# A change to a kernel

A Trainium2 kernel in raw Bass. Each change is traced through the code before it is run; then its result is given, and at the end why.

## The inputs

From the reference program:

~~~python
D_MODEL = 1024
BATCH = 1
SEQ = 512
DEPTH = 1
LRU_WIDTH = 1024
LRU_BLOCKS = 16
LRU_BLOCK_W = LRU_WIDTH // LRU_BLOCKS
CONV_WIDTH = 4
LRU_C = 8.0
HEAD_DIM = 64
N_Q_HEADS = 16
N_KV_HEADS = 4
Q_PER_KV = N_Q_HEADS // N_KV_HEADS
ATTN_WIDTH = N_Q_HEADS * HEAD_DIM
KV_WIDTH = N_KV_HEADS * HEAD_DIM
WINDOW = 128
BLOCK = 128
ROPE_THETA = 10000.0
D_FF = 2816
MACARON_SCALE = 0.5
NORM_EPS = 1e-6
MASK_VALUE = -1e30
IN_WIDTH = 2 * LRU_WIDTH + ATTN_WIDTH + 2 * KV_WIDTH + 2 * D_MODEL
IN_SPLITS = (
    LRU_WIDTH,
    2 * LRU_WIDTH,
    2 * LRU_WIDTH + ATTN_WIDTH,
    2 * LRU_WIDTH + ATTN_WIDTH + KV_WIDTH,
    2 * LRU_WIDTH + ATTN_WIDTH + 2 * KV_WIDTH,
    2 * LRU_WIDTH + ATTN_WIDTH + 2 * KV_WIDTH + D_MODEL,
)
DEPTH_2 = 2
GRID_W = 64
CTX_LEN = 256
N_EVEN = (DEPTH_2 + 1) // 2
N_ODD = DEPTH_2 // 2
EPS = 1e-6
FOURIER_GROUPS = 4
FOURIER_GROUP_DIM = 128
FOURIER_WIDTH = FOURIER_GROUPS * FOURIER_GROUP_DIM
CONV_GROUPS = 4
CONV_WIDTH_2 = 512
CONV_K = 3
def setup_inputs(seed=0):
    out = dict(first_inputs(seed))
    for name, value in second_inputs(seed + 1).items():
        if name != "x":
            out[name + "_2"] = value
    return out
def setup_inputs(seed=0):
    import zlib
    import numpy as np
    out = dict(_drawn_inputs(seed))
    spreads = {}
    factors = {'lru_b_a': 8.0,
     'lru_b_x': 8.0,
     'attn_sinks': 4.373,
     'ffn2_post_g': 2.977,
     'ctx_2': 4.66,
     'b_mod_2': 4.467,
     'norm_mix_g_2': 6.726,
     'norm_ffn_g_2': 35.295,
     'q_norm_g_2': 64.0,
     'k_norm_g_2': 64.0,
     'sink_logit_2': 8.0,
     'b_router_g_2': 64.0,
     'b_router_e_2': 64.0}
    for name, (base, spread) in spreads.items():
        noise = np.random.default_rng([zlib.crc32(name.encode()), seed]).standard_normal(out[name].shape)
        drawn = base * np.exp(spread * noise) if base else spread * noise
        out[name] = __import__('jax').numpy.asarray(drawn.astype(out[name].dtype))
    for name, factor in factors.items():
        out[name] = (out[name] * factor).astype(out[name].dtype)
    return out
~~~

## The kernel

This version passes the check below. Parts that the changes do not touch are left out, as marked.

~~~python
from contextlib import ExitStack
import numpy as np
import concourse.bass as bass
from concourse import mybir
F32 = mybir.dt.float32
F32R = mybir.dt.float32r
I32 = mybir.dt.int32
U32 = mybir.dt.uint32
ACT = mybir.ActivationFunctionType
ALU = mybir.AluOpType
AX = mybir.AxisListType
P = 128
D = 1024
KT = D // P
S = 512
C = 256
SC = S + C
FF = 2816
FT = FF // P
HD = 64
# ... lines 21 to 23 left out
NE = 32
NG = 4
EF = 512
MB = 64
NBMAX = -(-2 * SC // MB) + NE
TABW = NBMAX + 1
# ... lines 30 to 47 left out
LT = S // P
# ... lines 49 to 52 left out
MOD_TILES = 6 * D // P
MOD_SPLIT, MOD_SWITCH = 2 * MOD_TILES - 15, 3
MOD_OF = {1: [2 * t for t in range(MOD_SPLIT)],
# ... lines 56 to 60 left out
def dense_plan():
    rounds, loads, plan, at = 1, 0, {}, {"w": 0, "d": 0}
    for name, chunks, n in DENSE:
        kind = "d" if name.startswith("down") else "w"
        plan[name] = (rounds, loads, at[kind])
        rounds, loads = rounds + n, loads + chunks // 2
# ... lines 67 to 72 left out
CONSTS = [("ident", 128), ("ones", 128), ("swap1", 128), ("swap2", 128), ("headsum", 128), ("before", 128),
          ("mask1", 256), ("mask2", 384), ("eps", 1), ("half", 1), ("gdesc", NG), ("edesc", NE), ("head", 4 * P), ("of_head", 32), ("tri_lt", NE), ("tri_le", NE), ("count", max(TABW, MB)), ("spread", MB), ("tok", 2 * TT), ("thr", 16)]
# ... lines 75 to 84 left out
def program(nc, d):
    ctx = ExitStack()
    with ctx:
        def sb(name, shape, dt=F32):
            return ctx.enter_context(nc.sbuf_tensor(name, shape, dt))
        def sem(name):
            return ctx.enter_context(nc.semaphore(name))
# ... lines 92 to 102 left out
        w_low = [sb(f"w_low{s}", [P, SLOT], F32R) for s in range(2)]
        u_split = sb("u_split", [P, KT * SC], F32R)
        u_high = u_split[:, 0:KT * S].rearrange("p (k t) -> p k t", k=KT)
        u_low = sb("u_low", [P, KT, S], F32R)
        w_high = sb("w_high", [P, 2, PIECE], F32R)
        act_high = sb("act_high", [P, FT, S], F32R)
        act_low = sb("act_low", [P, FT, S], F32R)
        sb("big_rest", [P, BIG - 2 * FT * S])
        tabs_split = sb("tabs_split", [P, 4, S], F32R)
        cxt = cxt_s[:, :].rearrange("p (k t) -> p k t", k=KT)
        lat = sb("lat", [P, KT, S])
        vecs = sb("vecs", [P, VEC_N])
        consts = sb("consts", [P, CONST_N])
        mod = sb("mod", [P, 2, 6, KT, 2])
        amod = sb("amod", [P, 2, 2, 2, KT])
        half_g = sb("half_g", [P, 2, KT])
        lam8 = sb("lam8", [P, 8, KT])
        small = sb("small", [P, 96])
        rs = sb("rs", [P, SC])
        tmp = sb("tmp", [P, 4, S])
# ... lines 123 to 200 left out
        sq_out = part(m0_at + 2 * D, [KT, S])
        assert att2 <= FT * S and KT * SC <= ring_at[0]
        h_high, h_low = flat[1][:, 0:KT * SC].rearrange("p (k t) -> p k t", k=KT), u2_low
        wslot = [part(2048 * c, [2048]) for c in range(6)]
        wside = [v[:, 0:2048] for v in slot] + [ar_f[:, c * 2048:(c + 1) * 2048] for c in range(2)] + \
            [v[:, :, :].rearrange("p a t -> p (a t)") for v in (tabs, tmp)]
        m0 = 6 * 2048
        xg = part(m0, [D])
        xT = part(m0 + D, [KT, MB])
        hsil = part(m0 + D + EF, [EF])
        hmul = part(m0 + 2 * D, [EF])
        hT = part(m0 + 2 * D + EF, [EF // P, MB])
        ysb = part(m0 + 2 * D + EF + 256, [EF])
        scal = part(m0 + 3 * D + 256, [12, TT])
# ... lines 215 to 221 stand in the diff
        rt = third_at + 2 * D
        lg = part(rt, [TT, ROUTE])
        lgT = part(m0 + D, [SC])
        ge = part(rt + 216, [TT, NG])
        gsel = part(rt + 240, [TT, NG])
# ... lines 227 to 236 left out
        cmpb = part(rt + 2096, [TABW + 1])
        col = part(rt + 2096 + TABW + 1, [8])
        pos_f = part(rt + 2200, [2, 2, TT])
        place = part(rt + 2200 + 4 * TT, [2, TT])
        at_place = part(m0 + D, [2 * TT, P])
        in_block = part(m0 + D + 2 * TT * P, [2 * TT, TABW])
# ... lines 243 to 251 stand in the diff
        loaded, vecs_loaded, x_loaded = sem("loaded"), sem("vecs_loaded"), [sem(f"x_loaded{n}") for n in range(4)]
        small_loaded, dft_loaded = sem("small_loaded"), sem("dft_loaded")
        wload = [sem(f"wload{s}") for s in range(2)]
        full = [sem(f"full{j}") for j in range(4)]
        free = [sem(f"free{j}") for j in range(4)]
        phase_done = sem("phase_done")
        mod_load = [sem(f"mod_load{h}") for h in range(2)]
        mod_done, crow_loaded, crow_ready, tabs_loaded = (sem(n) for n in ("mod_done", "crow_loaded", "crow_ready", "tabs_loaded"))
        an_ready, lat_ready, vh_ready, v_ready = (sem(n) for n in ("an_ready", "lat_ready", "vh_ready", "v_ready"))
        sqk_ready, pair_ready, pair_summed = (sem(n) for n in ("sqk_ready", "pair_ready", "pair_summed"))
        sqd_ready, acc_ready = (sem(n) for n in ("sqd_ready", "acc_ready"))
        silu_ready, scaled_ready = sem("silu_ready"), sem("scaled_ready")
        sq_ready, ssum_ready, std_ready, u_ready = (sem(n) for n in ("sq_ready", "ssum_ready", "std_ready", "u_ready"))
        cond_ready, cxt_loaded, csq_ready = sem("cond_ready"), sem("cxt_loaded"), sem("csq_ready")
        wh_ready, wh_used, wl_ready = sem("wh_ready"), sem("wh_used"), sem("wl_ready")
        mh_ready, mu_ready, mx_ready = (sem(n) for n in ("mh_ready", "mu_ready", "mx_ready"))
        un_ready, ah_ready, act_ready = (sem(n) for n in ("un_ready", "ah_ready", "act_ready"))
        xc_ready, roped = sem("xc_ready"), sem("roped")
        lin_full, lin_free = sem("lin_full"), sem("lin_free")
        gx_ready, decay_ready, msq_ready, mult_ready = (sem(n) for n in ("gx_ready", "decay_ready", "msq_ready", "mult_ready"))
        rcol_full, rcol_ready = sem("rcol_full"), sem("rcol_ready")
        gate_ready = sem("gate_ready")
        rope_full, rope_free = sem("rope_full"), sem("rope_free")
        qsq_ready, qsum_full, qstd_ready, qn_ready = (sem(n) for n in ("qsq_ready", "qsum_full", "qstd_ready", "qn_ready"))
        qrec_ready, qspread_full = sem("qrec_ready"), sem("qspread_full")
        s_full, s_evac, max_ready = (sem(n) for n in ("s_full", "s_evac", "max_ready"))
        exp_ready, t_full, t_evac = (sem(n) for n in ("exp_ready", "t_full", "t_evac"))
        rec_ready, rec_full, rec_copied, o_full, o_evac = (sem(n) for n in ("rec_ready", "rec_full", "rec_copied", "o_full", "o_evac"))
        ac_full, ac_ready, dft_full = (sem(n) for n in ("ac_full", "ac_ready", "dft_full"))
        mrg_ready = sem("mrg_ready")
        routing = {n: sem(n) for n in ("lg_full", "lg_copied", "exps_in", "exps", "routed", "route_sums", "expert", "table",
                                       "xt_tr", "xt_cp", "xt_out", "y_last", "got0", "got1", "sum_ready", "sum_tr", "sum_read")}
        moe = [routing | {n: sem(f"{n}_{l}") for n in
# ... lines 285 to 303 stand in the diff
            return (len(ROUTED) + 2 * TT) * l + ROUTED.index(step) + 1
        def placed(l, n):
            return (len(ROUTED) + 2 * TT) * l + len(ROUTED) + n
        def route_sum(l, step):
            return len(ROUTE_SUMS) * l + ROUTE_SUMS.index(step) + 1
# ... lines 309 to 319 left out
        HALVES = [slice(h * PIECE, (h + 1) * PIECE) for h in range(2)]
# ... lines 321 to 326 left out
        def unit(second, U):
            n, kv, i = U // 8, U // 4 % 2, U % 4
            lo, hi = max(n - 1, 0), (min(n + 1, LT - 1) if second else n) + 1
            return 4 * kv + i, n, kv, lo, hi, (lo - n + 1) * P, hi - lo + (2 if second else 0)
# ... lines 331 to 364 left out
        @block.sync
        def _(sp):
# ... lines 367 to 372 left out
            def stream(name, its, first=0):
                r0, l0, c0 = plan[name]
                with sp.Fori(first, its) as i:
                    for s in range(2):
                        sp.wait_ge(full[2 * s + 1], r0 + i)
                        sp.dma_start(slot[s][:, 0:CHUNK],
                                     d["w"][bass.ds(c0 + 2 * i + s, 1)].rearrange("a p n -> (a p) n")).then_inc(wload[s], 16)
            def stream_down(name):
                r0, l0, c0 = plan[name]
                with sp.Fori(0, 2) as i:
                    for t in range(4):
# ... lines 384 to 388 left out
                        sp.dma_start(slot[s][:, :],
                                     d["wd"][bass.ds(c0 + 4 * i + t, 1)].rearrange("a p n -> (a p) n")).then_inc(wload[s], 16)
            def stream_paired(name, its):
                r0, l0, c0 = plan[name]
                with sp.Fori(0, its) as i:
                    for s in range(2):
# ... lines 395 to 397 left out
                        sp.dma_start(slot[s][:, 0:CHUNK],
                                     d["w"][bass.ds(c0 + 2 * i + s, 1)].rearrange("a p n -> (a p) n")).then_inc(wload[s], 16)
            def stream_experts(l):
                q = moe[l]
                w1 = d["w1"].rearrange("l e (p h k) f -> (l e) h p k f", h=2, p=P)
                w3 = d["w3"].rearrange("l e (p h k) f -> (l e) h p k f", h=2, p=P)
                w2 = d["w2"].rearrange("l e (p h k) f -> (l e) h p k f", h=2, p=P)
                ORDER = (0, 2, 1, 3, 4, 5)
# ... lines 406 to 412 stand in the diff
                        sp.wait_ge([mdone[l][0], q["gate_full"], mdone[l][1], q["up_full"], q["w2_done"], q["w2_done"]][c], done)
                        load(c, e, n)
                if l == 0:
                    sp.wait_ge(xc_ready, 2 * KT + 4)
                    for c in ORDER[3:]:
# ... lines 418 to 426 left out
                else:
                    sp.wait_ge(o_full, 2 * (UNITS // 4))
                    for c in ORDER:
                        load(c, 0)
                    sp.wait_ge(o_evac, 2 * (UNITS // 4))
                    for c in (4, 5):
                        load(c, 1, 1)
                    sp.wait_ge(full[3], R_WO + 2)
# ... lines 435 to 448 stand in the diff
                for c in ORDER[:3]:
                    load(c, e2, 2)
                sp.wait_ge(q["xt_out"], 16 * (TT * l + TILES_OF[l]))
                load(ORDER[3], e2, 2)
                sp.wait_ge(q["table"], l + 1)
                sp.wait_ge(q["gathered"], 16)
                for c in ORDER[4:]:
# ... lines 456 to 465 stand in the diff
            stream("gu2", 11)
            stream_down("down2")
            stream_paired("even_in", 4)
            stream_paired("even_out", 2)
            stream_experts(0)
# ... lines 471 to 480 left out
        @block.tensor
        def _(pe):
            phase = Phase(pe)
            norms = [0]
            def split_products(out, piece, low, high, ready, first, last, free_piece=True, low_ready=None):
                n = len(high)
                for k in range(n):
                    if ready:
                        ready(k)
                    for part_of, flag in ((high, first and k == 0), (low, False)):
# ... lines 491 to 495 left out
                for k in range(n):
                    mm = nc.tensor.matmul(out, piece[1][k], high[k], start=False, stop=(last and k == n - 1))
# ... lines 498 to 500 left out
            def pair_sum(J, pair):
                if J == 0 and pair == 0:
                    pe.wait_ge(loaded, 16)
                pe.wait_ge(pair_ready, KT // 2 * J + pair + 1)
                mm = nc.tensor.matmul(bank[4][:, :], ones, sq[:, 2 * (pair % 2), :], start=(pair == 0), stop=(pair == KT // 2 - 1))
                mm.then_inc(pair_summed if pair < KT // 2 - 1 else ssum_ready, 1)
            def opening(J, r0, w0, piece):
# ... lines 508 to 512 left out
                for k in range(KT):
                    pe.wait_ge(v_ready, KT * J + k + 1)
                    last = k == KT - 1
                    for j in range(3):
# ... lines 517 to 519 left out
                        if last:
                            mm.then_inc(wh_used, 1)
                        if j < 2:
                            mm = nc.tensor.matmul(bank[j][:, :], wl[k], uh[k], start=False, stop=last)
                            if last:
# ... lines 525 to 533 left out
            def gate_up(n, J):
                r0, _, _ = plan[f"gu{n}"]
# ... lines 536 to 546 left out
                with pe.Fori(1, GU_ROUNDS) as i:
                    for j in range(4):
                        tile(j, w0 + j + 1 + i * 4, r0 + i)
            def split_round(name, i, w0, parts, ready, rings=ffn_ring, js=range(4)):
                r0, _, _ = plan[name]
# ... lines 552 to 557 left out
            def split_dense(name, its, w0, parts, ready, rings=ffn_ring):
                with pe.Fori(0, its) as i:
                    split_round(name, i, w0, parts, ready, rings)
            def down(n):
                r0, _, _ = plan[f"down{n}"]
                w0 = PIECES_BEFORE[n]
                with pe.Fori(0, 2) as i:
# ... lines 565 to 583 left out
            def both_opening(w0, r0, ring, high, low0):
# ... lines 585 to 587 left out
                for k in range(KT):
                    pe.wait_ge(mu_ready, low0 + k + 1)
                    at, first, last = slice(k * P, (k + 1) * P), k == 0, k == KT - 1
                    for h in range(2):
                        for st, a, n in STREAMS:
                            nc.tensor.matmul(bank[2 * h + st][:, 0:n], ring(h)[:, at], u2_low[:, k, a:a + n], start=first, stop=False)
                            mm = nc.tensor.matmul(bank[2 * h + st][:, 0:n], ring(h)[:, at], high[:, k, a:a + n], start=False, stop=False)
                        if last:
                            mm.then_inc(wh_used, 1)
                        for st, a, n in STREAMS:
                            mm = nc.tensor.matmul(bank[2 * h + st][:, 0:n], w_low[0][:, HALVES[h]][:, at], high[:, k, a:a + n],
                                                  start=False, stop=last)
                            if last:
# ... lines 601 to 629 left out
            def att_scores(second, U):
                x, n, kv, lo, hi, _, per = unit(second, U)
# ... lines 632 to 634 left out
                for s in range(2):
                    h = slice(64 * s, 64 * s + 64)
                    mm = nc.tensor.matmul(bank[2 + s][:, 0:(hi - lo) * P], q[h, x, n * P:(n + 1) * P], k[h, kv, lo * P:hi * P],
# ... lines 638 to 670 left out
            def att_values(second, G, part=0, parts=1):
                U = 4 * G + 3
                x, n, kv, lo, hi, _, per = unit(second, U)
# ... lines 674 to 679 left out
                for y in range(part * per // parts, (part + 1) * per // parts):
                    tile = lo + y if y < hi - lo else LT + y - (hi - lo)
# ... lines 682 to 686 left out
            def moe_layer(l):
# ... lines 688 to 699 left out
                def rows(t):
# ... lines 701 to 705 left out
                for t in range(EARLY_ROWS):
                    rows(t)
# ... lines 708 to 712 left out
                nc.tensor.matmul(bank[3][:, 0:nt * NE], const("before"), flat_both, start=True, stop=False)
# ... lines 714 to 720 left out
                nc.tensor.matmul(bank[7][0:2, TABW:TABW + 2], nbb[0:NE, 0:2], ones[0:NE, 0:2], start=True, stop=True).then_inc(q["route_sums"], 1)
                for t in range(EARLY_ROWS, nt):
                    rows(t)
                for n in range(2 * nt):
                    pe.wait_ge(q["routed"], placed(l, n + 1))
                    mm = nc.tensor.matmul(bank[2][:, 0:TABW], at_place[:, n, :], in_block[:, n, :], start=(n == 0), stop=(n == 2 * nt - 1))
                    if n == 0:
                        nc.tensor.matmul(bank[6][0:2, 64:64 + TABW], ones[0:NE, 0:2], cmpb[0:NE, 0:TABW], start=True,
# ... lines 729 to 773 stand in the diff
                    pe.wait_ge(q["h_ready"], b + 1)
                    nc.tensor.matmul(bank[6][:, 0:MB], hmul[hi, 0:EF:EF // P], ident[hi, hi], start=True, stop=True)
                    for k in range(1, EF // P):
# ... lines 777 to 794 stand in the diff
                    out = bank[4][:, t * P:(t + 1) * P] if t < LT else bank[5][:, (t - LT) * P:(t - LT + 1) * P]
                    for k in range(KT):
                        mm = nc.tensor.matmul(out, ones, u2[:, k, t * P:(t + 1) * P], start=(k == 0), stop=(k == KT - 1))
                    if t == TT - 1:
                        mm.then_inc(ssum_ready, 1)
# ... lines 800 to 838 left out
            def mixer_free(t):
                held = t - 4 if t < GA + 2 or t >= OUT1 + 2 else t - 2
                pe.wait_ge(free[held % 4], done(held))
                if t in (OUT1 + 2, OUT1 + 3):
                    pe.wait_ge(s_evac, UNITS)
            def mixer_tile(t, lo, hi, ready=None):
# ... lines 845 to 848 left out
                for n in range(2 * KT):
# ... lines 850 to 854 left out
                    mm = nc.tensor.matmul(out, wh[n // 2], (lo, hi)[n % 2][n // 2], start=(n == 0), stop=False)
                mm.then_inc(wh_used, 1)
                pe.wait_ge(wl_ready, W_MIX + t + 1)
                for k in range(KT):
# ... lines 859 to 861 left out
                    mm = nc.tensor.matmul(out, wl[k], hi[k], start=False, stop=(k == KT - 1))
# ... lines 863 to 924 left out
            with pe.Fori(1, 4) as i:
# ... lines 926 to 948 left out
            for p in range(KT):
                s = p // 2 % 2
                pe.wait_ge(wl_ready, W_EO + p + 1)
                weights = tiles_of(out_ring(p), KT), tiles_of(w_low[s][:, HALVES[p % 2]], KT)
                for st, a, n in ((0, 0, S), (1, S, C)):
                    j = 2 * (p % 2) + st
                    pe.wait_ge(free[j], R_EO + p // 2)
                    split_products(bank[j][:, 0:n], [[w[k] for k in Y_ORDER] for w in weights],
# ... lines 957 to 1091 left out
        def _(act):
# ... lines 1093 to 1239 left out
            def moe_layer(l):
# ... lines 1241 to 1250 left out
                def rows(t):
# ... lines 1252 to 1256 left out
                    nc.scalar.activation(row[:, 512:D], bank[1][:, :], ACT.Copy).then_inc(q["xt_cp"], 1)
                    act.wait_ge(q["xt_cp"], TT * l + t + 1)
                    act.dma_start(d["rows"][l][t * P:(t + 1) * P, :], row).then_inc(q["xt_out"], 16)
# ... lines 1260 to 1265 left out
                def silu(b, first=False):
                    act.wait_ge(q["gate_full"], b + 1)
                    if not first:
                        act.wait_ge(q["h_ready"], b)
                    nc.scalar.activation(hsil[MB:2 * MB, :], bank[0][0:MB, :], ACT.Silu).then_inc(q["sg_ready"], 1)
                def copy_y(b, first=False):
                    act.wait_ge(q["w2_done"], b + 1)
# ... lines 1273 to 1276 left out
                last = act.value_load(exp_i[0:1, TABW:TABW + 1], min_val=2, max_val=NBMAX - 1)
# ... lines 1278 to 1292 left out
                if l == 0:
                    for p in range(4):
                        qkv_high(p)
                    for t in range(nt):
                        act.wait_ge(q["sum_read"], t + 1)
                        src = lat[:, :, t * P:(t + 1) * P] if t < LT else cxt[:, :, (t - LT) * P:(t - LT + 1) * P]
                        nc.scalar.activation(u2[:, :, t * P:(t + 1) * P], src, ACT.Square).then_inc(sq_ready, 1)
# ... lines 1300 to 1381 left out
            for p in range(2, OUT1):
# ... lines 1383 to 1405 left out
                if p in (GATE + 6, GATE + 7, GATE + 10, GATE + 11):
                    first = {6: 0, 7: 2, 10: 4, 11: 6}[p - GATE]
# ... lines 1408 to 1440 left out
            for dst, name in ((csd, "cs_d"), (c_ctx, "c_ctx"), (s_ctx, "s_ctx"), (c_lat, "c_lat"), (s_lat, "s_lat")):
                a, n = DFT_AT[name]
                src = d["dft"][:, a:a + n]
                if len(dst.shape) == 3:
                    src = src.rearrange("p (l t) -> p l t", l=dst.shape[1])
                act.dma_start(dst, src).then_inc(dft_loaded, 16)
# ... lines 1447 to 1572 left out
        def _(dve):
# ... lines 1574 to 1587 left out
            def junction(J, g, high_of=None, low_of=None, highs=None, lows=None):
                out = J > 0
                for k in range(KT + 2):
# ... lines 1591 to 1596 left out
                    if high_of and c >= 0:
# ... lines 1598 to 1602 left out
                        if c in (2, 4, 6, 7):
                            pair = c // 2 - 1 if c < 7 else 3
                            dve.wait_ge(sqk_ready, KT * J + 2 * pair + 2)
# ... lines 1606 to 1672 left out
            def ffn(n, J, g):
                taken = [0 if n == 1 else len(MOD_OF[1])]
                def mods(count):
                    for _ in range(count):
# ... lines 1677 to 1686 left out
                for i in range(GU_ROUNDS):
# ... lines 1688 to 1695 left out
                    def up(j):
                        dve.wait_ge(full[2 + j], r0 + 1 + i)
                        dve.wait_ge(silu_ready, done + j + 1)
                        nc.vector.tensor_tensor(tmp[:, j, :], tmp[:, j, :], bank[2 + j][:, :], ALU.mult).then_inc(free[2 + j], 1)
                        dve.drain()
                        nc.vector.tensor_tensor(tmp[:, j, :], tmp[:, j, :], rs[:, 0:S], ALU.mult).then_inc(scaled_ready, 1)
                    gate(0)
                    if i == 0:
# ... lines 1704 to 1708 left out
                        up(0)
                    else:
# ... lines 1711 to 1715 left out
                        up(0)
                        low(n, 4 * i + 4)
                        low(n, 4 * i + 5)
                    up(1)
# ... lines 1720 to 1737 left out
            def att_stats(second, U):
                x, n, kv, lo, hi, m0, per = unit(second, U)
                w = (hi - lo) * P
# ... lines 1741 to 1793 left out
            def moe_layer(l):
# ... lines 1795 to 1797 left out
                def over_last(dst, src, op):
                    nc.vector.tensor_reduce(dst, src, AX.X, op)
                    dve.drain()
                def first_max(dst, cand, src, best, desc, n):
                    nc.vector.tensor_tensor(cand, src, bc(best, n), ALU.is_equal)
# ... lines 1803 to 1806 left out
                    nc.vector.tensor_tensor(dst, cand, bc(scal[:, 11, 0:nt], n), ALU.is_equal)
# ... lines 1808 to 1853 left out
                nthr = -(-2 * SC // 2 // MB)
# ... lines 1855 to 1864 left out
                ovi = over[:, 0:nt, :].bitcast(I32)
                nc.vector.tensor_copy(ovi, rkv)
                dve.drain()
                nc.vector.tensor_scalar(ovi, ovi, MB.bit_length() - 1, None, ALU.logical_shift_right)
# ... lines 1869 to 1877 left out
                nc.vector.scalar_tensor_tensor(elv, start, float(MB), rkv, ALU.mult, ALU.add)
                nc.vector.tensor_scalar(cmpb[0:NE, 0:TABW], const("count")[0:NE, 0:TABW], col[0:NE, 2:3], None, ALU.is_ge)
                dve.drain().then_inc(q["routed"], 1)
                for which, src in ((0, elv), (1, ecv)):
                    nc.vector.tensor_tensor(picked[:, :, 0:nt, :], choices[:, :, 0:nt, :],
                                            src.unsqueeze(1).to_broadcast([P, 2, nt, NE]), ALU.mult)
# ... lines 1884 to 1887 left out
                nc.vector.scalar_tensor_tensor(place[:, :, 0:nt], blk, -float(MB), row, ALU.mult, ALU.add)
# ... lines 1889 to 1892 left out
                for t in range(nt):
                    for x in range(2):
                        nc.vector.tensor_scalar(in_block[:, 2 * t + x, :], const("count")[:, 0:TABW], pos_f[:, 1, x, t:t + 1],
                                                const("tok")[:, x * TT + t:x * TT + t + 1], ALU.is_equal, ALU.mult)
                        nc.vector.tensor_scalar(at_place[:, 2 * t + x, :].rearrange("p (n r) -> p n r", n=2),
                                                const("spread").unsqueeze(1).to_broadcast([P, 2, MB]), place[:, x, t:t + 1], None,
                                                ALU.is_equal).then_inc(q["routed"], 1)
# ... lines 1900 to 1905 stand in the diff
                nc.vector.tensor_scalar(tab_f, bank[2][:, 0:TABW], SC + 0.5, float(-SC), ALU.is_gt, ALU.mult)
                dve.drain()
                nc.vector.scalar_tensor_tensor(used, bank[2][:, 0:TABW], -1.0, used, ALU.add, ALU.add)
                dve.drain()
                nc.vector.tensor_tensor(tab_u[0:MB, :], used[0:MB, :], tab_f[0:MB, :], ALU.add)
                nc.vector.tensor_tensor(tab_u[MB:P, 0:TABW - 1], used[MB:P, 1:TABW], tab_f[MB:P, 1:TABW], ALU.add)
                nc.vector.tensor_scalar(out_u[:, :], used, 2.0, const("half"), ALU.mult, ALU.add)
                dve.drain().then_inc(q["table"], 1)
                def copy_x(b):
                    dve.wait_ge(q["xt_full"], b + 1)
                    nc.vector.tensor_copy(xT, bank[2][:, :]).then_inc(q["xt_ready"], 1)
                def mul(b, first=False):
                    dve.wait_ge(q["up_full"], b + 1)
                    dve.wait_ge(q["sg_ready"], b + 1)
                    if not first:
                        dve.wait_ge(q["htp_full"], b)
                    nc.vector.tensor_tensor(hmul[MB:2 * MB, :], hsil[MB:2 * MB, :], bank[0][MB:2 * MB, :], ALU.mult).then_inc(q["h_ready"], 1)
                def copy_h(b):
                    dve.wait_ge(q["htp_full"], b + 1)
                    nc.vector.tensor_copy(hT, bank[6][:, 0:EF // P * MB]).then_inc(q["ht_ready"], 1)
                dve.wait_ge(q["expert"], l + 1)
                last = dve.value_load(exp_i[0:1, TABW:TABW + 1], min_val=2, max_val=NBMAX - 1)
                copy_x(0)
                mul(0, first=True)
# ... lines 1930 to 1934 left out
                with dve.Fori(2, last + 1) as b:
# ... lines 1936 to 1939 left out
                for t in range(nt + 1):
                    if t < nt:
                        dve.wait_ge(q[f"got{t % 2}"], 32 * ((TT * l + t) // 2 + 1))
                        first, second = yrows[t]
                        nc.vector.tensor_scalar(first, first, scal[:, 7, t:t + 1], None, ALU.mult)
                        dve.drain()
                        nc.vector.scalar_tensor_tensor(first, second, scal[:, 8, t:t + 1], first, ALU.mult, ALU.add).then_inc(q["sum_ready"], 1)
                    if t > 0:
                        n = t - 1
                        dve.wait_ge(q["sum_tr"], TT * l + n + 1)
                        st, dst = (0, lat[:, :, n * P:(n + 1) * P]) if n < LT else (1, cxt[:, :, (n - LT) * P:(n - LT + 1) * P])
                        for k in range(KT):
                            x = nc.vector.scalar_tensor_tensor(dst[:, k, :], bank[2 * (n % 2) + k // 4][:, (k % 4) * P:(k % 4 + 1) * P],
                                                               mod[:, l, 5, k, st:st + 1], dst[:, k, :], ALU.mult, ALU.add)
# ... lines 1954 to 1975 left out
            def scaled(t, dst):
                dve.wait_ge(full[t % 4], done(t))
                nc.vector.tensor_tensor(dst, bank[t % 2 if t >= GA else t % 4][:, :], rs[:, 0:S], ALU.mult).then_inc(free[t % 4], 1)
# ... lines 1979 to 1992 left out
            def scans(first):
                for t in range(first, first + 2):
# ... lines 1995 to 1997 left out
                for t in range(first, first + 2):
# ... lines 1999 to 2008 left out
            def lru_gated(first):
                dve.wait_ge(gate_ready, first // 4 + 1)
                for t in range(first, first + 4):
# ... lines 2012 to 2025 left out
            def by_gate(t, gate, dst):
                dve.wait_ge(full[t % 4], done(t))
                nc.vector.scalar_tensor_tensor(dst, gate, 1.0, bank[t % 2][:, :], ALU.add, ALU.mult).then_inc(free[t % 4], 1)
# ... lines 2029 to 2036 left out
            for p in range(1, OUT1 + 1):
# ... lines 2038 to 2090 left out
                if p in (GATE + 7, GATE + 8, GATE + 11, GATE + 12):
                    first = {7: 0, 8: 2, 11: 4, 12: 6}[p - GATE]
                    for k in range(first, first + 2):
# ... lines 2094 to 2124 left out
            w2 = vec("conv_w2")
            def conv2(t):
# ... lines 2127 to 2129 left out
                nc.vector.tensor_scalar(yc, ct, w2[:, 4 + t:5 + t], None, ALU.mult)
                dve.drain()
                for a, n in ((0, S), (S, C)):
                    nc.vector.scalar_tensor_tensor(yc[:, a + 1:a + n], ct[:, a:a + n - 1], w2[:, t:t + 1], yc[:, a + 1:a + n], ALU.mult, ALU.add)
                dve.drain()
                for a, n in ((0, S), (S, C)):
                    nc.vector.scalar_tensor_tensor(yc[:, a:a + n - 1], ct[:, a + 1:a + n], w2[:, 8 + t:9 + t], yc[:, a:a + n - 1], ALU.mult, ALU.add)
# ... lines 2137 to 2234 left out
            moe_layer(1)
        @block.gpsimd
        def _(pool):
            phase = Phase(pool)
            def moe_layer(l):
# ... lines 2240 to 2258 stand in the diff
                def scatter_early(b):
                    if b > 0:
                        pool.wait_ge(q["y_written"], 16 * b)
                    pool.wait_ge(q["y_ready"], b + 1)
                    scatter_to(out_u[:, b:b + 1])
                def scatter(b, written="y_written"):
                    pool.wait_ge(q["y_written"], 16 * b)
                    pool.wait_ge(q["y_ready"], b + 1)
                    nc.gpsimd.tensor_copy(put_u[:, :], out_u[:, bass.ds(b, 1)])
                    pool.drain()
# ... lines 2269 to 2282 stand in the diff
                phase.end()
                phase.end()
            def low(s, at, ring, count, rings=ffn_ring):
                pool.wait_ge(wh_ready, count)
                nc.gpsimd.tensor_tensor(w_low[s][:, at], slot[s][:, at], rings[ring][:, 0:at.stop - at.start].bitcast(F32),
                                        ALU.subtract).then_inc(wl_ready, 1)
            def mod_loads(n):
                first = 0 if n == 1 else len(MOD_OF[1])
                for m in range(first, first + len(MOD_OF[n])):
# ... lines 2292 to 2301 left out
            with pool.Fori(1, 3) as i:
# ... lines 2303 to 2327 left out
def constants():
# ... lines 2329 to 2336 left out
    out["half"] = p[:, None] // MB
# ... lines 2338 to 2343 left out
    at = np.arange(MB)
    out["spread"] = np.tile(at // 4 + 16 * (at % 4), (P, 1))
    out["count"] = np.tile(np.arange(max(TABW, MB)), (P, 1))
    place = np.arange(2)[:, None] * SC + P * np.arange(TT)
    out["tok"] = 1 + p[:, None] + place.reshape(1, -1)
    out["thr"] = np.tile(MB * np.arange(16), (P, 1))
    return fields({k: np.asarray(v, np.float32) for k, v in out.items()}, CONSTS)
def rope_tables():
# ... lines 2352 to 2356 left out
    axis = (p % HD) // half
    out += [np.stack([by_axis[a][0][:, x % n] for a, x in zip(axis, p)]),
            np.stack([by_axis[a][1][:, x % n] * (-1.0 if x % half < n else 1.0) for a, x in zip(axis, p)])]
    return np.stack(out, 1).astype(np.float32)
def fourier():
    def pair(n):
        ang = 2 * np.pi * ((np.arange(n)[:, None] * np.arange(n)[None, :]) % n) / n
        return np.cos(ang) / np.sqrt(n), np.sin(ang) / np.sqrt(n)
    def rows(m):
        return m.reshape(-1, P, m.shape[1]).transpose(1, 0, 2).reshape(P, -1)
    (cd, sd), (cc, sc), (cl, sl) = pair(P), pair(C), pair(S)
    out = {"cs_d": np.concatenate([cd, sd], 1), "c_ctx": rows(cc), "s_ctx": rows(-sc), "c_lat": rows(cl), "s_lat": rows(-sl)}
    return fields({k: v.astype(np.float32) for k, v in out.items()}, DFT)
def kernel(**inputs):
# ... lines 2371 to 2375 left out
    a = 2 * D + D
    kvw = NH // 4 * HD
    gate, xb, wq = w_in[:, 0:D], w_in[:, D:2 * D], w_in[:, 2 * D:a][:, order]
    wk, wv, g_lru, g_att = w_in[:, a:a + kvw], w_in[:, a + kvw:a + 2 * kvw], w_in[:, a + 2 * kvw:a + 2 * kvw + D], w_in[:, a + 2 * kvw + D:]
    def ffn(n):
        gu = x[f"ffn{n}_w_gu"][0]
        g, u = (t.reshape(D, FF // 256, 256) for t in (gu[:, :FF], gu[:, FF:]))
        return tiles(np.stack([g, u], 2).reshape(D, 2 * FF))
    def down(n):
        return x[f"ffn{n}_w_down"][0].reshape(FT, P, KT, P).transpose(2, 1, 0, 3).reshape(KT, P, SLOT)
    w = np.concatenate([ffn(1), tiles(xb), tiles(wq), tiles(wk), moving(wv), tiles(g_att), tiles(gate), tiles(g_lru),
                        tiles(x["w_proj_lru"][0]), tiles(x["w_proj_attn"][0][order]), tiles(x["w_out"][0]), ffn(2),
                        tiles(w_in2), tiles(x["w_out_even_2"][0]), tiles(qkv[:, D:D + kvw]), tiles(qkv[:, 0:D][:, order]),
                        moving(qkv[:, D + kvw:]), tiles(x["w_o_2"][0][order])])
# ... lines 2390 to 2402 left out
    arrays = {"consts": constants(), "dft": fourier(), "vecs": fields(named, VECS),
              "x": x["x"][0].T.reshape(KT, P, S).transpose(1, 0, 2), "ctx": x["ctx_2"][0].T.reshape(KT, P, C).transpose(1, 0, 2),
              "w": w, "wm": x["w_mod_2"].transpose(0, 2, 1).reshape(2 * MOD_TILES, P, D),
              "crow": np.stack([np.tile(c.reshape(1, D), (P, 1)) for c in (x["c_2"], x["c_ctx_2"])]), "rope": rope_tables(), "wd": np.concatenate([down(1), down(2)]),
              "lru_w": lru_w.reshape(2, KT, P, P).transpose(2, 0, 1, 3),
              "wr": route_w.reshape(2, KT, P, ROUTE).transpose(0, 2, 1, 3), "w1": x["w1_2"], "w3": x["w3_2"], "w2": x["w2_2"]}
# ... lines 2409 to 2412 left out
    d["rows"] = [nc.dram_tensor(f"rows{l}", (t, D), F32, kind="Internal").ap() for l, t in enumerate((SC, S))]
    d["yb"] = [nc.dram_tensor(f"yb{l}", (4 * SC, D // 2), F32, kind="Internal").ap() for l in range(2)]
# ... lines 2415 to 2417 left out
    return np.ascontiguousarray(out.transpose(2, 1, 0).reshape(1, S, D))
~~~

## The check

Each version is built for the chip and then run in the instruction-level simulator with its race detector on. The run must end, and the outputs must be finite and agree with the reference within bounds. A version can fail by a data race, a semaphore race, a deadlock, NaN or inf, wrong values, a read of memory that it has not written, or a refusal by the build. The simulator fills memory that was never written with NaN and refuses most reads of bytes that still belong to an earlier tile.

## Change 1, to the kernel above

~~~diff
--- before.py
+++ after.py
@@ -215,7 +215,7 @@
         third_at = m0 + 3 * D + 256 + 12 * TT
         wthird = [ar_u[:, c * 2048:(c + 1) * 2048] for c in (0, 2, 1)] + [part(third_at + c * 2048, [2048]) for c in range(3)]
         wsets = [wslot, wside, wthird]
-        rotated = 12
+        rotated = 10
         assert m0 == m0_at
         yrows = [[part((2 * t + x) * D, [D]) for x in range(2)] for t in range(TT)]
         row_bufs = [xg] + [part(third_at + n * D, [D]) for n in range(2)] + [part(m0 + D, [D])]
@@ -243,9 +243,9 @@
         used, tab_f = (part(rt + 2200 + 6 * TT + TABW * n, [TABW]) for n in range(2))
         tab_u = sb("tab_u", [P, TABW], U32)
         out_u = sb("out_u", [P, TABW], U32)
-        idx_u = sb("idx_u", [MB, 1], U32)
+        idx_u = sb("idx_u", [P, 1], U32)
         put_u = sb("put_u", [P, 1], U32)
-        exp_i = sb("exp_i", [1, TABW + 1], I32)
+        exp_i = sb("exp_i", [1, TABW + 2], I32)
         two_banks = [ctx.enter_context(nc.psum_tensor(f"bank{2 * i}_{2 * i + 1}", [P, 1024], F32)) for i in range(2)]
         bank = [two_banks[i // 2][:, (i % 2) * 512:(i % 2 + 1) * 512] for i in range(4)]
         bank += [ctx.enter_context(nc.psum_tensor(f"bank{i}", [P, 512], F32)) for i in range(4, 8)]
@@ -285,19 +285,20 @@
                           ("gathered", "xt_full", "xt_ready", "gate_full",
                            "up_full", "sg_ready", "h_ready", "htp_full", "ht_ready", "y_ready", "y_written",
                            "w2_done")} for l in range(2)]
-        mload = [[sem(f"mload{c}_{l}") for c in range(6)] for l in range(2)]
-        sload, tload = [sem(f"sload{c}") for c in range(6)], [sem(f"tload{c}") for c in range(6)]
+        mload = [[sem(f"mload{g}_{l}") for g in range(3)] for l in range(2)]
+        sload = [[sem(f"sload{g}_{l}") for g in range(3)] for l in range(2)]
+        tload = [sem(f"tload{g}") for g in range(3)]
         mdone = [[sem(f"mdone{c}_{l}") for c in range(2)] for l in range(2)]
         stored = sem("stored")
         block = ctx.enter_context(nc.Block())
         TILES_OF = [TT, LT]
-        def loads(l, b, c):
-            uses = rotated // 3
+        GROUP = (0, 1, 0, 1, 2, 2)
+        def loads(l, b, g):
             if b % 3 == 0:
-                return mload[l][c], 16 * (b // 3 + 2)
+                return mload[l][g], 32 * (b // 3 + 2)
             if b % 3 == 1:
-                return sload[c], 16 * ((uses + 1) * l + b // 3 + 2)
-            return tload[c], 16 * (uses * l + b // 3 + 1)
+                return sload[l][g], 32 * (b // 3 + 2)
+            return tload[g], 32 * ((rotated // 3) * l + b // 3 + 1)
         ROUTED = "onehot", "nblk", "cmp"
         ROUTE_SUMS = "logits", "counts", "ranks", "starts", "exp_row", "tab_full"
         def routed(l, step):
@@ -406,7 +407,7 @@
                 def load(c, e, n=0, wanted=None):
                     dst = wsets[n][c].rearrange("p (k f) -> p k f", k=4 if c < 4 else 2)
                     src = (w1, w3, w2)[c // 2][bass.ds(e + l * NE, 1), c % 2].rearrange("e p k f -> (e p) k f")
-                    sp.dma_start(dst, src, cond=wanted).then_inc((mload[l], sload, tload)[n][c], 16)
+                    sp.dma_start(dst, src, cond=wanted).then_inc((mload[l], sload[l], tload)[n][GROUP[c]], 16)
                 def block_of(b, done, n=0):
                     e = sp.value_load(exp_i[0:1, bass.ds(b, 1)], min_val=0, max_val=NE - 1)
                     for c in ORDER:
@@ -435,14 +436,15 @@
                     for c in ORDER[:4]:
                         load(c, 1, 1)
                 sp.wait_ge(q["expert"], l + 1)
-                last = sp.value_load(exp_i[0:1, TABW:TABW + 1], min_val=rotated + 3, max_val=NBMAX - 1)
+                last = sp.value_load(exp_i[0:1, TABW:TABW + 1], min_val=15, max_val=NBMAX - 1)
+                pairs = sp.value_load(exp_i[0:1, TABW + 1:TABW + 2], min_val=2, max_val=NBMAX // 2 - rotated // 2)
                 e0 = sp.value_load(exp_i[0:1, 0:1], min_val=0, max_val=NE - 1)
                 for c in ORDER:
-                    sp.wait_ge(mload[l][c], 16)
+                    sp.wait_ge(mload[l][GROUP[c]], 32)
                     load(c, e0, wanted=e0 > 0)
                 e1 = sp.value_load(exp_i[0:1, 1:2], min_val=0, max_val=NE - 1)
                 for c in ORDER:
-                    sp.wait_ge(sload[c], 16 * (rotated // 3 + 1) * l + 16)
+                    sp.wait_ge(sload[l][GROUP[c]], 32)
                     load(c, e1, 1, wanted=e1 != 1)
                 e2 = sp.value_load(exp_i[0:1, 2:3], min_val=0, max_val=NE - 1)
                 sp.wait_ge(q["xt_tr"], TT * l + TILES_OF[l])
@@ -456,10 +458,14 @@
                     load(c, e2, 2)
                 for b in range(3, rotated):
                     block_of(b, b - 2, b % 3)
-                block_of(rotated, rotated - 2)
-                with sp.Fori(rotated + 1, last + 1) as b:
-                    block_of(b, b)
-                sp.wait_ge(q["w2_done"], 2)
+                block_of(rotated, rotated - 2, 1)
+                block_of(rotated + 1, rotated, 0)
+                with sp.Fori(1, pairs) as i:
+                    block_of(2 * i + rotated, 2 * i + rotated - 1, 1)
+                    block_of(2 * i + rotated + 1, 2 * i + rotated, 0)
+                with sp.Fori(2 * pairs + rotated, last + 1) as b:
+                    block_of(b, b, 1)
+                sp.wait_ge(q["gate_full"], last + 1)
             stream("gu1", 11, first=1)
             stream_down("down1")
             stream("mixer", MIXER_PIECES // 4)
@@ -729,45 +735,43 @@
                                          stop=True).then_inc(q["route_sums"], 1)
                 mm.then_inc(q["route_sums"], 1)
                 lo, hi = slice(0, MB), slice(MB, 2 * MB)
-                def spread_x(b, pair=None):
-                    if pair is None:
-                        pe.wait_ge(q["gathered"], 16 * (b - rotated // 2 + 1))
-                    else:
-                        pe.wait_ge(q["gathered"], 16 * (pair + 1))
-                    part = lo if pair is None or b % 2 == 0 else hi
+                def spread_x(b, part, fetched):
+                    pe.wait_ge(q["gathered"], 16 * fetched)
                     nc.tensor.matmul(bank[2][:, 0:MB], xg[part, 0:D:KT], ident[part, part], start=True, stop=True)
                     for k in range(1, KT):
                         tr = nc.tensor.transpose(bank[2][:, k * MB:(k + 1) * MB], xg[part, k:D:KT], ident[part, part])
                     tr.then_inc(q["xt_full"], 1)
-                def weights(b, c, held):
-                    if held is None:
-                        pe.wait_ge(mload[l][c], 16 * (b - rotated + rotated // 3 + 2))
-                        return wslot[c]
-                    pe.wait_ge(*loads(l, b, c))
-                    return wsets[held][c]
-                def up(b, held=None):
+                def rotating(b):
+                    return wsets[b % 3], lambda g: loads(l, b, g)
+                def in_main(n):
+                    return wslot, lambda g: (mload[l][g], 32 * n)
+                def in_side(n):
+                    return wside, lambda g: (sload[l][g], 32 * n)
+                def up(b, held, first=False):
+                    w, landed = held
                     pe.wait_ge(q["xt_ready"], b + 1)
-                    if held is None or b > 0:
+                    if not first:
                         pe.wait_ge(q["h_ready"], b)
                     for c in range(2):
-                        w1, w3 = weights(b, c, held), weights(b, 2 + c, held)
+                        pe.wait_ge(*landed(c))
                         for k in range(4):
                             flags = dict(start=(c == 0 and k == 0), stop=(c == 1 and k == 3))
-                            ga = nc.tensor.matmul(bank[0][lo, :], xT[:, 4 * c + k, :], w1[:, k * EF:(k + 1) * EF], **flags)
+                            ga = nc.tensor.matmul(bank[0][lo, :], xT[:, 4 * c + k, :], w[c][:, k * EF:(k + 1) * EF], **flags)
                             if k == 3:
                                 ga.then_inc([mdone[l][0], q["gate_full"]][c], 1)
-                            mm = nc.tensor.matmul(bank[0][hi, :], xT[:, 4 * c + k, :], w3[:, k * EF:(k + 1) * EF], **flags)
+                            mm = nc.tensor.matmul(bank[0][hi, :], xT[:, 4 * c + k, :], w[2 + c][:, k * EF:(k + 1) * EF], **flags)
                         mm.then_inc([mdone[l][1], q["up_full"]][c], 1)
-                def out(b, held=None):
+                def out(b, held, first=False):
+                    w, landed = held
                     pe.wait_ge(q["ht_ready"], b + 1)
-                    if held is None or b > 0:
+                    if not first:
                         pe.wait_ge(q["y_ready"], b)
+                    pe.wait_ge(*landed(2))
                     for c in range(2):
-                        w2 = weights(b, 4 + c, held)
                         for k in range(2):
                             for n, half in enumerate((lo, hi)):
                                 mm = nc.tensor.matmul(bank[4][half, :], hT[:, 2 * c + k, :],
-                                                      w2[:, k * D + n * 512:k * D + (n + 1) * 512],
+                                                      w[4 + c][:, k * D + n * 512:k * D + (n + 1) * 512],
                                                       start=(c == 0 and k == 0), stop=(c == 1 and k == 1))
                     mm.then_inc(q["w2_done"], 1)
                 def spread_h(b):
@@ -777,18 +781,21 @@
                         tr = nc.tensor.transpose(bank[6][:, k * MB:(k + 1) * MB], hmul[hi, k:EF:EF // P], ident[hi, hi])
                     tr.then_inc(q["htp_full"], 1)
                 pe.wait_ge(q["expert"], l + 1)
-                last = pe.value_load(exp_i[0:1, TABW:TABW + 1], min_val=rotated + 3, max_val=NBMAX - 1)
-                spread_x(0, 0)
+                last = pe.value_load(exp_i[0:1, TABW:TABW + 1], min_val=15, max_val=NBMAX - 1)
+                pairs = pe.value_load(exp_i[0:1, TABW + 1:TABW + 2], min_val=2, max_val=NBMAX // 2 - rotated // 2)
+                def block(b, held, part, fetched, first=False):
+                    up(b, held, first)
+                    spread_x(b + 1, part, fetched)
+                    spread_h(b)
+                    out(b, held, first)
+                spread_x(0, lo, 1)
                 for b in range(rotated):
-                    up(b, b % 3)
-                    spread_x(b + 1, (b + 1) // 2 if b + 1 < rotated else None)
-                    spread_h(b)
-                    out(b, b % 3)
-                with pe.Fori(rotated, last + 1) as b:
-                    up(b)
-                    spread_x(b + 1)
-                    spread_h(b)
-                    out(b)
+                    block(b, rotating(b), (hi, lo)[b % 2], (b + 1) // 2 + 1, b == 0)
+                with pe.Fori(0, pairs) as i:
+                    block(2 * i + rotated, in_side(i + 5), hi, i + rotated // 2 + 1)
+                    block(2 * i + rotated + 1, in_main(i + 6), lo, i + rotated // 2 + 2)
+                with pe.Fori(pairs + rotated // 2, last + 1 - pairs - rotated // 2) as n:
+                    block(n + pairs + rotated // 2, in_side(n), lo, n + 2)
                 phase.end()
                 def token_sums(t):
                     pe.wait_ge(sq_ready, SQ_DONE + t + 1)
@@ -1900,6 +1907,9 @@
                 dve.wait_ge(q["route_sums"], route_sum(l, "exp_row"))
                 nc.vector.tensor_scalar(exp_i[0:1, 0:TABW], bank[6][0:1, 64:64 + TABW], float(NE - 1), None, ALU.min)
                 nc.vector.tensor_scalar(exp_i[0:1, TABW:TABW + 1], bank[7][0:1, TABW:TABW + 1], -1.0, None, ALU.add)
+                nc.vector.tensor_scalar(exp_i[0:1, TABW + 1:TABW + 2], bank[7][0:1, TABW:TABW + 1], -1.0 - rotated, None, ALU.add)
+                dve.drain()
+                nc.vector.tensor_scalar(exp_i[0:1, TABW + 1:TABW + 2], exp_i[0:1, TABW + 1:TABW + 2], 1, None, ALU.logical_shift_right)
                 dve.drain().then_inc(q["expert"], 1)
                 dve.wait_ge(q["route_sums"], route_sum(l, "tab_full"))
                 nc.vector.tensor_scalar(used, bank[2][:, 0:TABW], 0.5, float(4 * SC), ALU.is_lt, ALU.mult)
@@ -2240,19 +2250,24 @@
                 q, nt = moe[l], TILES_OF[l]
                 pool.wait_ge(q["table"], l + 1)
                 pool.wait_ge(q["xt_out"], 16 * (TT * l + nt))
+                def gather_rows(rows, places):
+                    pool.indirect_dma_start(out=rows, out_offset=None, in_=d["rows"][l],
+                                            in_offset=bass.IndirectOffsetOnAxis(ap=places, axis=0),
+                                            bounds_check=SC - 1, oob_is_err=False).then_inc(q["gathered"], 16)
                 def gather_pair(m):
                     if m > 0:
                         pool.wait_ge(q["xt_full"], 2 * m)
-                    pool.indirect_dma_start(out=xg, out_offset=None, in_=d["rows"][l],
-                                            in_offset=bass.IndirectOffsetOnAxis(ap=tab_u[:, 2 * m:2 * m + 1], axis=0),
-                                            bounds_check=SC - 1, oob_is_err=False).then_inc(q["gathered"], 16)
+                    gather_rows(xg, tab_u[:, 2 * m:2 * m + 1])
+                def gather_next(b):
+                    pool.wait_ge(q["xt_full"], b)
+                    nc.gpsimd.tensor_copy(idx_u[:, :], tab_u[:, bass.ds(b, 1)])
+                    pool.drain()
+                    gather_rows(xg, idx_u[:, :])
                 def gather(b):
                     pool.wait_ge(q["xt_full"], b)
-                    nc.gpsimd.tensor_copy(idx_u[:, :], tab_u[0:MB, bass.ds(b, 1)])
+                    nc.gpsimd.tensor_copy(idx_u[0:MB, :], tab_u[0:MB, bass.ds(b, 1)])
                     pool.drain()
-                    pool.indirect_dma_start(out=xg[0:MB, :], out_offset=None, in_=d["rows"][l],
-                                            in_offset=bass.IndirectOffsetOnAxis(ap=idx_u[:, :], axis=0),
-                                            bounds_check=SC - 1, oob_is_err=False).then_inc(q["gathered"], 16)
+                    gather_rows(xg[0:MB, :], idx_u[0:MB, :])
                 def scatter_to(places, written="y_written"):
                     pool.indirect_dma_start(out=d["yb"][l], out_offset=bass.IndirectOffsetOnAxis(ap=places, axis=0), in_=ysb,
                                             in_offset=None, bounds_check=4 * SC - 1, oob_is_err=False).then_inc(q[written], 16)
@@ -2269,14 +2284,18 @@
                     scatter_to(put_u[:, :], written)
                 gather_pair(0)
                 pool.wait_ge(q["expert"], l + 1)
-                last = pool.value_load(exp_i[0:1, TABW:TABW + 1], min_val=rotated + 3, max_val=NBMAX - 1)
-                for m in range(1, rotated // 2):
+                last = pool.value_load(exp_i[0:1, TABW:TABW + 1], min_val=15, max_val=NBMAX - 1)
+                pairs = pool.value_load(exp_i[0:1, TABW + 1:TABW + 2], min_val=2, max_val=NBMAX // 2 - rotated // 2)
+                for m in range(1, rotated // 2 + 1):
                     gather_pair(m)
                     scatter_early(2 * m - 2)
-                    scatter_early(2 * m - 1)
-                gather(rotated)
-                scatter_early(rotated - 2)
-                with pool.Fori(rotated, last + 1) as b:
+                    if 2 * m < rotated:
+                        scatter_early(2 * m - 1)
+                with pool.Fori(0, pairs) as i:
+                    gather_next(2 * i + rotated + 2)
+                    scatter(2 * i + rotated - 1)
+                    scatter(2 * i + rotated)
+                with pool.Fori(2 * pairs + rotated, last + 1) as b:
                     gather(b + 1)
                     scatter(b - 1)
                 scatter(last, written="y_last")
~~~

### Trace

1. Hunks in order.
- `rotated` goes from 12 to 10.
- `idx_u` grows to 128 partitions, and `exp_i` by one column (index TABW+1).
- `mload`, `sload`, `tload` become one semaphore per chunk group. `GROUP = (0, 1, 0, 1, 2, 2)`, `sload` becomes per layer, and `loads` counts in 32s.
- `load` increments the group semaphore. The sync stream reads `pairs`, waits 32 before the conditional reloads, loads later blocks alternately into sets 1 and 0 and the tail blocks into set 1, and ends with a wait on `gate_full`.
- Tensor engine: `up`, `out` take a held set. There is a pair loop, then a tail loop.
- Vector engine: writes `exp_i[TABW+1]`, then shifts it.
- Pool: `gather_next` fetches 128 rows. Pair and tail loops replace the single loop.

2. Constants. NBMAX = 24 + 32 = 56 and TABW = 57. `exp_i[TABW]` is nblk-1 = `last`, and the new column is nblk-11 = `last`-10, shifted right by one. For `last` = 15 that is 5>>1 = 2, for 55 it is 45>>1 = 22. Declared limits are 2 and 28-5 = 23. Layer 1 routes 1024 choices in blocks of 64, so at least 16 blocks and `last` ≥ 15. Layer 0 has more. The bounds hold.

3. Vector operands. The column is written from PSUM fp32 into int32, as its neighbour is. A `dve.drain()` stands between that write and the in-place shift, and another carries the `expert` increment. `logical_shift_right` with an integer immediate on int32 is the form already used on `ovi`. The Trainium skill (VectorE scalar operands and raw-bit mode) states that logical shifts are exact on the 32-bit lane. Every reader of `pairs` has a preceding wait on `expert`, on sync, tensor and Pool alike. Closed.

4. Does each block run exactly once on the tensor engine? The static loop runs 0..9. The pair loop runs 10+2i and 11+2i, up to 2p+9 (p = `pairs`). The tail has n from p+5 to `last`-p-5, so block n+p+5 goes from 2p+10 to `last`. With `last`-10 equal to 2p or 2p+1 that is one or two blocks. For `last` = 15, p = 2: pairs 10..13, tail 14, 15. For `last` = 16, p = 3: pairs 10..15, tail 16. All covered.

5. Load counts in set 1 (`sload[l]`, 32 per full set of a group). The preload makes 1, the conditional reload 2. Blocks 1, 4, 7 therefore see 2, 3, 4, matching `b // 3 + 2`. Block 10 is load 5, and `in_side(i + 5)` at i=0 asks 5. At i=p-1 it asks p+4. Tail block 2p+10 asks n = p+5, the next asks p+6. They agree.

6. Set 0 (`mload`): blocks 0, 3, 6, 9 are 2, 3, 4, 5. Block 11 is 6, and `in_main(i + 6)` asks 6. Set 2: blocks 2, 5, 8 give three loads per layer, and `32 * ((rotated // 3) * l + b // 3 + 1)` asks 1, 2, 3, then 4, 5, 6 in layer 1. They agree.

7. Can a shared group semaphore reach a count early? The DMA page warns that two DMAs in flight on one semaphore can satisfy a wait meant for the first. Here each wait asks for the full total of both DMAs in the generation. The next generation of group 0 starts only after `mdone[l][0]`, incremented by a matmul that follows `pe.wait_ge(*landed(c))`, so both older DMAs had landed. Group 1 follows `gate_full`, group 2 `w2_done`, with the same waits before them. In the reload loop the first chunk of a group waits for 32. The second chunk's wait is already met on the same queue, which needs nothing more because both preloads landed. `up` reads w[c] and w[2+c] after group c, `out` reads w[4], w[5] after group 2. Closed.

8. Are the buffers free before overwriting? `block_of(10, 8, 1)`: set 1 was last read by block 7, and count 8 covers it. `block_of(11, 10, 0)`: set 0 by block 9, count 10. Pair i: side last by 2i+8, wait 2i+9; main last by 2i+9, wait 2i+10. Tail: wait b, stronger than needed for the first block and exact for the second. The per-chunk list ties c=0, 1 to gate products, 2, 3 to up products, 4, 5 to `w2_done`. Closed.

9. Gathers. `gather_pair` m=0..5 fetches blocks 0..11; m=5 waits `xt_full` ≥ 10. `spread_x(b+1)` at b=9 takes block 10 from lo with 6 fetched, right. Pair i=0: block 11 from hi with 6, block 12 from lo with 7. The seventh gather is `gather_next(12)`, after `xt_full` ≥ 12, when both halves have been read. The last pair fetches 2p+10 and 2p+11 as number p+6. Tail block 2p+10 spreads block 2p+11 from lo with n+2 = p+7, which is `gather(2p+11)`. Consistent.

10. Index memory. Pair gathers read at most column 2·22+10 = 54 of `tab_u` for real `pairs`, or 56 at the declared limit. The upper half is written for columns 0..55, so no unwritten column is read. The tail reads up to column 56, lower half only, which is written. A block past the end holds an out-of-range row number, skipped by the bounds check, leaving finite old rows in `xg`. All 128 rows of `idx_u` are copied before `gather_next`. Its rewrite waits for an `xt_full` whose producer waited on the earlier gather, so the old index read is over.

11. Scatters: early 0..8 (m=5 omits 9), pair i does 2i+9 and 2i+10 up to 2p+8, tail b-1 from 2p+9 to `last`-1, then `last`. None is missed.

12. Deadlock? At i=0 Pool waits `xt_full` ≥ 12, set during block 10 after `out(9)`, which needs `y_ready` 9. That is block 8's copy, needing scatters only through 7, already issued. Pool then scatters 9 and 10. `gather_next(14)` needs block 12's spread, hence `out(11)` with `y_ready` 11, hence scatter 9, already issued. No cycle. The sync queue issues each block's loads before any wait that needs that block.

13. End of the phase: set 1 is now live in the last block, while before it ended at block 10. `wside` is `slot`, `ar_f`, `tabs`, `tmp`. `sp.wait_ge(q["gate_full"], last + 1)` covers chunks 0 and 1, that is `slot`, since matmuls complete in order. Could `tabs` (chunk 4) be reloaded by sync immediately after, while `out(last)` reads it? The lines after `stream_experts(0)` are left out, so this stays open. Vector work after the loop waits on `got0`/`got1`, downstream of `y_last` and so of the last `w2_done`. `yrows` spans exactly `wslot`, and its loads follow the same chain.

14. Names: the inner `block` function is local to `moe_layer`, so the outer `block` object survives. Semaphore count falls. SBUF growth is a few bytes.

15. Forecast. All counts, buffer releases and loop ends agree. The riskiest new access is the last block's read of set 1 against later refills. For `slot` it closes by the `gate_full` wait for `last + 1`. For the Vector engine it closes by the `got0`/`got1` chain. A reload of `tabs` in the omitted sync lines is the remaining doubt, and would be a data race. A pass is expected.

Verdict before the run: it passes the check (chance of passing: 80 in 100).

### Result

The version passed the check. It also gave the right result on a Trainium2 chip.

## Why change 1 passed

A near version failed with a data race:

~~~text
RaceCondition: Single-core race (core 0)
WRITE(slot0) without proper synchronization with prior op READ(slot0) which is PE instruction #7643, but this WRITE is only synchronized with PE instructions through #7642. The current op is SDMA packets on HWDGE queue of SP (qSPDynamicHW) engines 0,1,2,3,4,5,6,7,8,9,10,11,12,13,14,15 (#310 on engine 0).
Prior Instruction I-6751 :  PE Matmult wait:S[sload0_0]>=R[PE_tmp_6748] out=[dt.float32@bank0_1_set:[[1024, 64], [1, 512]]] in=[dt.float32@slot0_set:[[2816, 128], [1, 512]], dt.float32@big_set+13312:[[22560, 128], [1, 64]]] start_tensor_calc=True stop_tensor_calc=False tile_size=(128, 64) tile_position=(0, 0) 
[cut]
~~~

From that version to this one:

~~~diff
--- before.py
+++ after.py
@@ -466,5 +466,5 @@
                 with sp.Fori(2 * pairs + rotated, last + 1) as b:
                     block_of(b, b, 1)
-                sp.wait_ge(q["w2_done"], 2)
+                sp.wait_ge(q["gate_full"], last + 1)
             stream("gu1", 11, first=1)
             stream_down("down1")
~~~

The easiest place to break is the end of the sync stream. The tail loop always runs and always uses set 1, so block `last` reads `wside`, whose first two chunks are `slot`. `block_of(b, b, 1)` at b = `last` proves only that block `last`-1 is finished.

The near version then waited `sp.wait_ge(q["w2_done"], 2)`, a count already passed. Its message fits: the SP DMA writes `slot0` synchronised through PE #7642, while PE #7643 reads it. That read opens an `up` in a loop: `sload0_0`, bank 0, start set, stop clear. Likely it is the last block's first gate product in layer 0; the refilling stream is left out.

`sp.wait_ge(q["gate_full"], last + 1)` is met by the last block's `ga` on `w[1]`, its final read of `slot`. The skill's TensorE page states that MATMULs start and complete in program order, so all earlier `slot` reads are over.

Before the change, set 1 was last read at block 10. The loop's waits, up to `last` of at least 15, covered that, so the weak wait was harmless.

The deciding rule comes from code and message: a wait before a refill must cover the last reader, by its own count or by a later one that proves it over.

The trace in hindsight. Step 13 decided it: it saw that set 1 is now live in the last block and that the `gate_full` wait covers chunks 0 and 1. The recounts in steps 4 to 6, 8, 9 and 11 hold.

Step 12 rested on left-out lines for what `copy_y` waits on, and step 13 for the `got0`/`got1` chain. The doubt on `tabs` was left open on omitted sync lines; the passing run showed no such race, though the line that orders it is not printed.

To carry over. When a loop's last trip moves to another buffer set, check that the wait before that set's next refill covers the last trip's reads, since waits inside the loop cover only the trip before.
